# A change to a kernel

A Trainium2 kernel in Tile for eight cores. Each change is traced through the code before it is run; then its result is given, and at the end why.

## The inputs

From the reference program:

~~~python
D_MODEL = 1024
BATCH = 1
SEQ = 2048
DEPTH = 1
GLA_HEADS = 4
GLA_DK = 64
GLA_DV = 128
GLA_GATE_RANK = 16
GLA_GATE_TAU = 16.0
GLA_CHUNK = 64
GLA_QK = GLA_HEADS * GLA_DK
GLA_V = GLA_HEADS * GLA_DV
ATTN_HEADS = 8
ATTN_HEAD_DIM = 64
ATTN_DIM = ATTN_HEADS * ATTN_HEAD_DIM
DILATED_PAIRS = ((128, 1), (512, 4), (2048, 16))
ATTN_BLOCK = 128
MIX_WIDTH = GLA_V + ATTN_DIM
IN_SPLITS = (GLA_QK, GLA_QK, GLA_V, GLA_V, GLA_GATE_RANK, ATTN_DIM, ATTN_DIM, ATTN_DIM)
IN_WIDTH = sum(IN_SPLITS)
D_FF = 2816
CONV_WIDTH = 3
N_MOD = 6
EPS = 1e-6
kernel_name = "hybrid_gla_dilated_attn_convffn_block"
_drawn_inputs = setup_float32
def setup_float32(seed: int = 0) -> dict:
    key = jax.random.key(0)
    ks = jax.random.split(key, 17)
    f32 = jnp.float32
    L = DEPTH
    def nrm(k, shape, scale):
        return jax.random.normal(k, shape, f32) * scale
    return {
        "x": nrm(ks[0], (BATCH, SEQ, D_MODEL), 1.0),
        "c": nrm(ks[1], (BATCH, D_MODEL), 1.0),
        "w_ada": nrm(ks[2], (L, D_MODEL, N_MOD * D_MODEL), 0.5 * D_MODEL ** -0.5),
        "b_ada": nrm(ks[3], (L, N_MOD * D_MODEL), 0.02),
        "norm1_g": 1.0 + nrm(ks[4], (L, D_MODEL), 0.02),
        "w_in": nrm(ks[5], (L, D_MODEL, IN_WIDTH), D_MODEL ** -0.5),
        "gla_w_gate": nrm(ks[6], (L, GLA_GATE_RANK, GLA_QK), GLA_GATE_RANK ** -0.5),
        "gla_b_gate": nrm(ks[7], (L, GLA_QK), 0.02),
        "gla_norm_g": 1.0 + nrm(ks[8], (L, GLA_DV), 0.02),
        "q_norm_g": 1.0 + nrm(ks[9], (L, ATTN_HEAD_DIM), 0.02),
        "k_norm_g": 1.0 + nrm(ks[10], (L, ATTN_HEAD_DIM), 0.02),
        "w_out": nrm(ks[11], (L, MIX_WIDTH, D_MODEL), MIX_WIDTH ** -0.5),
        "norm2_g": 1.0 + nrm(ks[12], (L, D_MODEL), 0.02),
        "w_up": nrm(ks[13], (L, D_MODEL, 2 * D_FF), D_MODEL ** -0.5),
        "conv_w": nrm(ks[14], (L, CONV_WIDTH, 2 * D_FF), CONV_WIDTH ** -0.5),
        "conv_b": nrm(ks[15], (L, 2 * D_FF), 0.02),
        "w_down": nrm(ks[16], (L, D_FF, D_MODEL), D_FF ** -0.5),
    }
def setup_float32(seed=0):
    import zlib
    import numpy as np
    out = dict(_drawn_inputs(seed))
    spreads = {}
    factors = {'norm1_g': 8.0,
     'gla_b_gate': 8.0,
     'gla_norm_g': 8.0,
     'q_norm_g': 8.0,
     'k_norm_g': 8.0,
     'norm2_g': 8.0,
     'conv_b': 8.0}
    for name, (base, spread) in spreads.items():
        noise = np.random.default_rng([zlib.crc32(name.encode()), seed]).standard_normal(out[name].shape)
        drawn = base * np.exp(spread * noise) if base else spread * noise
        out[name] = __import__('jax').numpy.asarray(drawn.astype(out[name].dtype))
    for name, factor in factors.items():
        out[name] = (out[name] * factor).astype(out[name].dtype)
    return out
def setup_inputs():
    return {k: jnp.asarray(v).astype(jnp.bfloat16) for k, v in setup_float32(0).items()}
~~~

## The kernel

This version passes the check below. Parts that the changes do not touch are left out, as marked.

~~~python
import numpy as np
import ml_dtypes
import concourse.bass as bass
from concourse import mybir, dve_ops
from concourse.libnrt import PhysicalAddress, get_dma_mask_from_physical, logical_to_physical_core_id
BF = mybir.dt.bfloat16
F32 = mybir.dt.float32
ALU = mybir.AluOpType
ACT = mybir.ActivationFunctionType
AX = mybir.AxisListType
EPS = 1e-6
NEG = -1e30
DBG = None
GROUPS = [list(range(8))]
DIL = (1, 4, 16)
# ... lines 16 to 18 left out
        "gla_w_gate": (None, None, a4),
        "gla_b_gate": (None, a4),
    }
# ... lines 22 to 35 stand in the diff
            sel[i, r, 4 * (i % 32) + r] = 1.0
    for r in range(16):
        for i in range(128):
            sel[i, 4 + r, 16 * (i % 8) + r] = 1.0
    misc = np.zeros((128, 128 + 4 + 16 + 128 + 256), np.float32)
    misc[:, 0:128] = np.eye(128)
    misc[:, 128:132] = (q[:, None] // 32) == np.arange(4)[None, :]
    misc[:, 132:148] = (q[:, None] // 8) == np.arange(16)[None, :]
    misc[:, 148:276] = q[:, None] <= q[None, :]
    misc[0:64, 276:340] = 1.0 / 64
    misc[0:64, 404 + 64:404 + 128] = 1.0 / 64
    delta = np.zeros((16, 16), np.float32)
# ... lines 48 to 58 stand in the diff
    flag_d = nc.inline_tensor(flag_np, "c_flag")
    pid = nc.partition_id()
    x = ins["x"][0]
# ... lines 62 to 66 left out
    H = slice(64, 128)
    L = slice(0, 64)
    from contextlib import ExitStack
    top = ExitStack()
    with top:
        keep = top.enter_context(tc.sbuf_pool(name="keep", bufs=1, side="left"))
# ... lines 73 to 81 left out
        def bank(dt=F32, shape=None):
            return PS.tile(shape or [128, 512], dt, name="bank")
# ... lines 84 to 94 left out
        misc = keep.tile([128, 532], BF, name="misc")
        ident = misc[:, 0:128]
        wgate = keep.tile([16, 128], BF, name="wgate")
        flag = keep.tile([128, 1], F32, name="flag")
        delta = keep.tile([16, 16], F32, name="delta")
        modT = keep.tile([128, 48], F32, name="modT")
        mod = modT[:]
# ... lines 102 to 127 left out
        epsb = keep.tile([128, 1], F32, name="epsb")
# ... lines 129 to 147 left out
        bias = keep.tile([128, 3], F32, name="bias")
# ... lines 149 to 158 left out
        sqj = [EP.tile([128, 1024], BF, name=f"sqj{a}") for a in range(2)]
        glo = EP.tile([16, 256], BF, name="glo")
        ws = [XP.tile([128, 8, 128], BF, name=f"ws{i}") for i in range(3)]
# ... lines 162 to 168 stand in the diff
        kA = PP.tile([128, 2048], BF, name="kA")
        hO = PP.tile([128, 8, 2, 130], BF, name="gsq")
        kV = PP.tile([128, 16, 4, 128], BF, name="kV")
        Sb = PP.tile([128, 16, 128], BF, name="Sb")
        wr = [PP.tile([128, 4, 512], BF, name=n) for n in ("Asb", "S")]
        coll = ExitStack()
        cc = coll.enter_context(tc.collective(replica_groups=GROUPS, shared_outs=[modT[:, 0:16], XTs[0][:], XTs[1][:], XT1[:], GL[:]], sems=5))
        cps = bank(BF, [128, 1024])
        nc.tensor.transpose(cps[:, 0:8], svA[0:8, :], ident[0:8, 0:8])
        csg = keep.tile([128, 8], F32, name="csg")
        nc.vector.scalar_tensor_tensor(sqj[0][:], xw[:, 0, :], 1.0 / 1024, xw[:, 0, :], ALU.mult, ALU.mult, accum_out=ss[:, 0:1])
        nc.scalar.activation(csg[:], cps[:, 0:8], ACT.Exp, scale=-1.0)
        nc.scalar.activation(ss[:, 0:1], ss[:, 0:1], ACT.Ln, bias=epsb[:])
        nc.scalar.activation(ss[:, 0:1], ss[:, 0:1], ACT.Exp, scale=-0.5)
# ... lines 183 to 198 left out
        inc_m = cc.remote_dma_broadcast_einops(modT[:, 0:16].rearrange("p (r f) -> p r f", r=8), mod2[:], remote_sem=cc.sems[0], repeat="R p f -> S p R f")
        incx = []
        for a in range(2):
# ... lines 202 to 206 left out
            if a == 0:
                for i in range(2):
                    (nc.scalar.copy if i else nc.vector.tensor_copy)(yT[a][:, 4 * i:4 * i + 4, :], tp[:, 4 * i:4 * i + 4, :])
                for i in range(2):
                    incx.append(cc.remote_dma_broadcast_einops(
                        XTs[i][:].rearrange("p r k t -> p r (k t)"), yT[a][:, 4 * i:4 * i + 4, :].rearrange("p k t -> p (k t)"),
                        remote_sem=cc.sems[1 + i], repeat="R p f -> S p R f"))
            else:
                nc.scalar.copy(yT[a][:], tp[:])
                incx.append(cc.remote_dma_broadcast_einops(
                    XT1[:].rearrange("p r k t -> p r (k t)"), yT[a][:].rearrange("p k t -> p (k t)"),
                    remote_sem=cc.sems[3], repeat="R p f -> S p R f"))
# ... lines 219 to 229 left out
        cc.wait_inc(cc.sems[0], inc_m, acquire=[modT[:, 0:16]])
# ... lines 231 to 244 left out
        def vecs():
            tps = bank(BF, [128, 1024])
            nc.tensor.transpose(tps[:, 0:128], sv1[:, :], ident)
            nc.tensor.transpose(tps[:, 128:256], sv2[:, :], ident)
            nc.vector.tensor_copy(vec1[:], tps[:, 0:118])
            nc.vector.tensor_copy(vec2[:], tps[:, 128:128 + 93])
            nc.vector.tensor_scalar(gq[:], vec2[:, 89:90], 0.125, None, ALU.mult)
        def glr():
            gl_ps = bank()
            for k in range(8):
                nc.tensor.matmul(gl_ps[0:16, 0:256], lhsT=wglr[:, k, :], rhs=hO[:, k, :, 2:130], start=k == 0, stop=k == 7)
            nc.scalar.copy(glo[:], gl_ps[0:16, 0:256])
            inc = cc.remote_dma_broadcast_einops(GL[:], glo[:], remote_sem=cc.sems[4], repeat="R p f -> S p R f")
            nc.gpsimd.memset(wv[0:1, 0, 0:1], 0.0)
# ... lines 259 to 265 stand in the diff
            nc.sync.dma_start(out=sel[:], in_=sel_d[:, :, :])
            return inc
        def halo_a():
            nc.vector.scalar_tensor_tensor(yh, xh[:], 1.0 / 1024, xh[:], ALU.mult, ALU.mult, accum_out=ss[0:4, 2:3])
            nc.scalar.activation(ss[0:4, 2:3], ss[0:4, 2:3], ACT.Ln, bias=epsb[0:4, :])
            nc.scalar.activation(ss[0:4, 2:3], ss[0:4, 2:3], ACT.Exp, scale=-0.5)
            nc.vector.tensor_scalar(yh, xh[:], ss[0:4, 2:3], None, ALU.mult)
        def halo():
            tp = bank(BF, [128, 8, 4])
            for k in range(8):
                nc.tensor.transpose(tp[:, k, :], yh[0:4, 128 * k:128 * k + 128], ident[0:4, 0:4])
            nc.vector.tensor_copy(yTh[:], tp[:])
            nc.vector.tensor_tensor(yTh[:], yTh[:], g1[:].unsqueeze(2).to_broadcast([128, 8, 4]), ALU.mult)
# ... lines 279 to 303 left out
        ones = keep.tile([128, 128], BF, name="ones")
        nc.gpsimd.memset(ones[:], 1.0 / 1024)
        cc.wait_inc(cc.sems[4], inc_g, acquire=[GL[:]])
# ... lines 307 to 314 left out
        def bias_v():
# ... lines 316 to 319 left out
            nc.gpsimd.tensor_tensor(ws[2][:], wv[:], g1[:].unsqueeze(2).to_broadcast([128, 8, 128]), ALU.mult)
        def r_proj(m):
            rp = bank()
# ... lines 323 to 327 left out
        AP_ = attn.enter_context(tc.sbuf_pool(name="attn", bufs=1, side="left", reuse_waits="tile"))
        qraw = AP_.tile([128, 2048], F32, name="qraw")
        kraw = AP_.tile([128, 2048], F32, name="kraw")
        vcm = AP_.tile([128, 2048], BF, name="vcm")
        Gt = AP_.tile([128, 2, 2048], BF, name="G")
        G = Gt[:].rearrange("p a b -> p (a b)").bitcast(F32)
# ... lines 334 to 341 stand in the diff
        fx = AP_.tile([128, 16, 15], F32, name="fx")
        fz = keep.tile([128, 16], F32, name="fz")
        def tokview(t, a, g):
# ... lines 345 to 347 left out
        def proj(w, i, dst, a, g):
            if (a, g) == (0, 0) and i < 2:
                pp = pproj["kq"[i]]
            else:
                pp = bank()
                for k in range(8):
                    nc.tensor.matmul(pp[:], lhsT=w[:, k, :], rhs=xt(a, g, k), start=k == 0, stop=k == 7)
            nc.scalar.activation(tokview(dst[:], a, g), r4v(pp[:]), ACT.Identity, bias=bias[:, i:i + 1])
# ... lines 356 to 367 left out
        def gates(j):
            cs = slice(512 * j, 512 * j + 512)
            gp = bank()
# ... lines 371 to 373 left out
        def gates_log(hf):
            cs = slice(1024 * hf, 1024 * hf + 1024)
            nc.scalar.activation(G[H, cs], G[H, cs], ACT.Exp, scale=-1.0)
            nc.scalar.activation(G[H, cs], G[H, cs], ACT.Ln, bias=1.0)
        def gates_scan(j):
            cs = slice(512 * j, 512 * j + 512)
# ... lines 380 to 383 left out
        def gates_sub(j):
            cs = slice(512 * j, 512 * j + 512)
            nc.gpsimd.tensor_tensor(G[H, cs].rearrange("p (c t) -> p c t", t=32), T[H, cs].rearrange("p (c t) -> p c t", t=32),
                                    mid[:, 16 * j:16 * j + 16].unsqueeze(2).to_broadcast([64, 16, 32]), ALU.subtract)
        def gates_exp(hf):
            cs = slice(1024 * hf, 1024 * hf + 1024)
            nc.scalar.activation(kG[H, cs], G[H, cs], ACT.Exp, scale=-1.0 / 16)
            nc.scalar.activation(qG[H, cs], G[H, cs], ACT.Exp, scale=1.0 / 16, bias=ln8[H, :])
        def gates2():
            nc.gpsimd.memset(bst[H, :], 0.0)
            nc.gpsimd.tensor_copy(bst[H, 1:17], T[H, 127:2048:128])
# ... lines 395 to 397 left out
            nc.gpsimd.tensor_tensor(fx[H, :, 6:10], midg, bst[H, 0:16].unsqueeze(2).to_broadcast([64, 16, 4]), ALU.subtract)
            nc.gpsimd.tensor_tensor(fx[H, :, 10:14], bst[H, 1:17].unsqueeze(2).to_broadcast([64, 16, 4]), midg, ALU.subtract)
            nc.gpsimd.memset(fz[H, :], 0.0)
            nc.gpsimd.tensor_tensor(fx[H, :, 14:15], bst[H, 1:17].unsqueeze(2), bst[H, 0:16].unsqueeze(2), ALU.subtract)
        def pass1(di, r, n):
            d = DIL[di]
            b = r * (16 // d) + n
            w = 256 if n else 128
            q0 = r + d * 128 * n
# ... lines 407 to 417 stand in the diff
                    pass1(*lst.pop(0))
        proj_kq(0, 0)
        for i in range(3):
            nc.vector.memset(VA[i][:, :, 64:128], 1.0)
# ... lines 422 to 446 left out
        MIX = keep.tile([128, 2, 8, 130], BF, name="MIX")
        coll2 = ExitStack()
        cc = coll2.enter_context(tc.collective(replica_groups=GROUPS, shared_outs=[modT[:, 16:48], MIX[:]], sems=5))
        inc_m = cc.remote_dma_broadcast_einops(modT[:, 16:48].rearrange("p (r f) -> p r f", r=8), mod4[:], remote_sem=cc.sems[0], repeat="R p f -> S p R f")
        cc.wait_inc(cc.sems[0], inc_m, acquire=[modT[:, 16:48]])
# ... lines 452 to 464 left out
        FW = top.enter_context(tc.sbuf_pool(name="ffw", bufs=1, side="right", reuse_waits="tile"))
# ... lines 466 to 471 left out
        def load_up(u):
# ... lines 473 to 475 left out
            ups.append(t)
# ... lines 477 to 479 left out
        kE, qS = kqE[:, 0, :], kqE[:, 1, :]
# ... lines 481 to 484 left out
        def scaled(dst, src, s, eng):
            for c0 in range(0, 16, 8):
                eng.tensor_tensor(sub4(dst)[:, c0:c0 + 8], sub4(src)[:, c0:c0 + 8], fx[H, c0:c0 + 8, s:s + 4].unsqueeze(3).to_broadcast([64, 8, 4, 32]), ALU.mult)
        FI = {(1, 0): 0, (2, 1): 1, (3, 2): 2, (2, 0): 3, (3, 1): 4, (3, 0): 5}
# ... lines 489 to 502 stand in the diff
            vt = bank(BF, [128, 8, 128])
            for j in range(8):
                b = 8 * hf + j
# ... lines 506 to 520 stand in the diff
            nc.vector.scalar_tensor_tensor(mneg[:], pm[:, 0:16], -1.0, tneg[:], ALU.mult, ALU.min)
        def merge4():
            nc.vector.tensor_copy(mxb[:, 16:32], mx[:, 16:32])
            nc.vector.tensor_tensor(r4[:], mxb[:, 16:32].unsqueeze(2).to_broadcast([128, 16, 4]), misc[:, 128:132].unsqueeze(1).to_broadcast([128, 16, 4]), ALU.mult)
            pm = bank()
            for r in range(4):
                nc.tensor.matmul(pm[:, 0:16], lhsT=sel[:, r, :], rhs=r4[:, 4 * r:4 * r + 4, :], start=r == 0, stop=r == 3)
            nc.vector.tensor_tensor(tneg[:], pm[:, 0:16], mx[:, 0:16], ALU.max)
            nc.vector.tensor_scalar(tneg[:], tneg[:], -1.0, None, ALU.mult)
        mneg = AP_.tile([128, 16], BF, name="mneg")
# ... lines 531 to 549 stand in the diff
        PC = ps2.enter_context(tc.psum_pool(name="psacc", bufs=1, reuse_waits="tile"))
        acc = [PC.tile([128, 512], F32, name=f"acc{i}") for i in range(4)]
# ... lines 552 to 575 stand in the diff
            ap = gbank(F32, [128, 4, 128])
            for c4 in range(4):
                c = 4 * b4 + c4
                for I in range(4):
                    nc.tensor.matmul(ap[:, c4, 32 * I:32 * I + 32], lhsT=kV[:, c, I, :], rhs=qG[:, 128 * c + 32 * I:128 * c + 32 * I + 32], start=True, stop=True)
            nc.vector.tensor_tensor(Asb[:, 4 * b4:4 * b4 + 4, :], ap[:], causal.unsqueeze(1).to_broadcast([128, 4, 128]), ALU.mult)
        def g_out(b4):
            op = gbank(F32, [128, 4, 128])
            for c4 in range(4):
                c = 4 * b4 + c4
                nc.tensor.matmul(op[:, c4, :], lhsT=VG[:, c, :], rhs=Asb[:, c, :], start=c4 == 0, stop=False)
            for c4 in range(4):
                c = 4 * b4 + c4
                nc.tensor.matmul(op[:, c4, :], lhsT=Sb[:, c, :], rhs=qS[:, 128 * c:128 * c + 128], start=False, stop=c4 == 3)
            nc.vector.tensor_copy(send[H, b4 // 2, 4 * (b4 % 2):4 * (b4 % 2) + 4, 2:130], op[H, :, :])
        def send_half(P, a, sem):
            if a == 0:
                nc.gpsimd.memset(send[P, 0, 0, 0:2], 0.0)
            else:
                nc.gpsimd.tensor_copy(send[P, 1, 0, 0:2], send[P, 0, 7, 128:130])
# ... lines 596 to 614 stand in the diff
            for z in range(2):
                nc.vector.tensor_scalar(rs[H, z:8:2, :], rs[H, z:8:2, :], vec2[H, 91 + z:92 + z], None, ALU.mult)
        def g_own_a(a):
# ... lines 618 to 634 stand in the diff
            nc.scalar.activation(lr[L, :], lr[H, :], ACT.Exp, scale=-1.0)
            nc.vector.tensor_tensor(send[L, bk // 2, 4 * (bk % 2):4 * (bk % 2) + 4, 2:130], acc[bk][L, :].rearrange("p (s t) -> p s t", s=4),
                                    lr[L, :].rearrange("p (s t) -> p s t", s=4), ALU.mult)
            if bk == 1:
                send_half(L, 0, 3)
        def pack(blocks):
            cur, tot, res = [], 0, []
            for di, r, n, u0, u1 in blocks:
                w = 128 * (u1 - u0)
                if tot + w > 512:
                    res.append(cur)
                    cur, tot = [], 0
                cur.append((di, r, n, u0, u1, tot))
                tot += w
            res.append(cur)
            return res
# ... lines 651 to 658 stand in the diff
                j = i
# ... lines 660 to 666 stand in the diff
                k0 = r + d * 128 * n
                q0 = k0 + d * 128 * u0
# ... lines 669 to 680 stand in the diff
                    continue
                for u in range(u0, u1):
                    p = pt[:, o + 128 * (u - u0):o + 128 * (u - u0) + 128]
                    if di == 1:
                        nc.tensor.matmul(acc[n + u][:, r:r + 4 * 127 + 1:4], lhsT=vt, rhs=p, start=False, stop=u == 0 and r == 3 and n < 2)
                    else:
                        bk, c0 = (n + u) // 4, 128 * ((n + u) % 4)
                        nc.tensor.matmul(acc[bk][:, c0:c0 + 128], lhsT=vt, rhs=p, start=(n, u) in ((0, 0), (3, 1)), stop=(n, u) in ((11, 0), (14, 1)))
                if di == 1 and r == 3 and n < 2:
# ... lines 690 to 703 stand in the diff
        for args in late:
            pv(*args)
        send_half(L, 1, 4)
# ... lines 707 to 709 left out
        FP = top.enter_context(tc.sbuf_pool(name="ffn", bufs=1, side="right", reuse_waits="tile"))
        P3 = top.enter_context(tc.psum_pool(name="ps3", bufs=1, reuse_waits="tile"))
        wd = FP.tile([128, 22, 1024], BF, name="wd")
# ... lines 713 to 720 left out
        nc.sync.dma_start(out=g2_d[:, :].rearrange("m p -> p m"), in_=mod[:, 40:48])
        nc.sync.dma_start(out=g2b[:], in_=g2_d[:, :].rearrange("m p -> (m p)").unsqueeze(0).to_broadcast([128, 1024]))
        def bank3():
            return P3.tile([128, 512], F32, name="b3", bufs=4)
        x1b = FP.tile([128, 8, 2, 130], BF, name="x1b")
        x1q = FP.tile([128, 8, 2, 130], BF, name="x1q")
        x1r = FP.tile([128, 8, 2, 130], BF, name="x1r")
        g2n = FP.tile([128, 8], F32, name="g2n")
        nc.vector.scalar_tensor_tensor(g2n[:], mod[:, 32:40], 1.0, vec1[:, 16:24], ALU.add, ALU.mult)
        rs2 = FP.tile([128, 2, 130], F32, name="rs2")
        rsb = FP.tile([128, 2, 130], BF, name="rsb")
        h2 = FP.tile([128, 8, 2, 130], BF, name="h2")
        def w_out_half(a, hooks={}):
            for m in range(8):
                hooks.get(m, lambda: None)()
                wp = bank3()
                for k in range(8):
                    nc.tensor.matmul(wp[:, 0:130], lhsT=wout[:, k, 128 * m:128 * m + 128], rhs=MIX[:, a, k, :], start=k == 0, stop=k == 7)
                nc.vector.scalar_tensor_tensor(x1b[:, m, a, :], wp[:, 0:130], mod[:, 16 + m:17 + m], xT[:, m, a, :], ALU.mult, ALU.add)
                if m % 2:
                    nc.scalar.activation(x1q[:, m - 1:m + 1, a, :], x1b[:, m - 1:m + 1, a, :], ACT.Square)
        def norm2_mm(a):
            s2 = bank3()
            for m in range(8):
                nc.tensor.matmul(s2[:, 0:130], lhsT=ones[:], rhs=x1q[:, m, a, :], start=m == 0, stop=m == 7)
            nc.scalar.activation(rs2[:, a, :], s2[:, 0:130], ACT.Ln, bias=epsb[:])
            nc.scalar.activation(rsb[:, a, :], rs2[:, a, :], ACT.Exp, scale=-0.5)
        def norm2(a, halves=(0, 4)):
            for m0 in halves:
                nc.vector.tensor_tensor(x1r[:, m0:m0 + 4, a, :], x1b[:, m0:m0 + 4, a, :], rsb[:, a, :].unsqueeze(1).to_broadcast([128, 4, 130]), ALU.mult)
                for m in range(m0, m0 + 4):
                    if m % 2 == 1:
                        nc.scalar.activation(h2[:, m, a, :], x1r[:, m, a, :], ACT.Identity, bias=mod[:, 24 + m:25 + m], scale=g2n[:, m:m + 1])
                    else:
                        nc.vector.tensor_scalar(h2[:, m, a, :], x1r[:, m, a, :], g2n[:, m:m + 1], mod[:, 24 + m:25 + m], ALU.mult, ALU.add)
            if a == 0 and 4 in halves:
                nc.vector.tensor_scalar(h2[:, :, 0, 0:2], h2[:, :, 0, 0:2], flag[:], None, ALU.mult)
        w_out_half(0)
        w_out_half(1, {1: lambda: norm2_mm(0), 4: lambda: norm2(0, (0,)), 6: lambda: norm2(0, (4,))})
        up0 = [bank3() for _ in range(3)] + [P3.tile([128, 512], F32, name="dn", bufs=3) for _ in range(3)]
        def up_half(i, a):
            for k in range(8):
                nc.tensor.matmul(up0[i][:, 130 * a:130 * a + 130], lhsT=ups[i // 4][:, i % 2, k, 128 * (i % 4 // 2):128 * (i % 4 // 2) + 128], rhs=h2[:, k, a, :], start=k == 0, stop=k == 7)
        up_half(0, 0)
        norm2_mm(1)
        for i in range(1, 6):
            up_half(i, 0)
        norm2(1)
        for i in range(6):
            up_half(i, 1)
        nc.scalar.preload_act_table_set("silu_and_others")
        x1t = FP.tile([128, 2, 1024], BF, name="x1t")
        def x1_rows(a):
            xt_ = P3.tile([128, 8, 128], BF, name="b3", bufs=4)
            for m in range(8):
                nc.tensor.transpose(xt_[:, m, :], x1b[:, m, a, 2:130], ident)
            nc.vector.tensor_copy(x1t[:, a, :], xt_[:].rearrange("p m t -> p (m t)"))
        act = FP.tile([128, 22, 256], BF, name="act")
        def w0(m): return vec1[:, 74 + m:75 + m]
# ... lines 780 to 782 left out
        def gate(j, cv):
            sg = FP.tile([128, 2, 128], BF, name="sg", bufs=4)
            nc.scalar.activation(sg[:], cv[0][:], ACT.Silu)
            nc.gpsimd.tensor_tensor(act[:, j, :].rearrange("p (a t) -> p a t", a=2), sg[:], cv[1][:], ALU.mult)
        prev = None
        for u in range(NU):
            if u in (3, 5):
                x1_rows(u // 4)
            for jj in range(2):
                j = 2 * u + jj
                cv, t0s, uu = [], [], []
                for z in range(2):
                    m = 22 * z + j
                    if 2 * j + z < 6:
                        up = up0[2 * j + z]
                    else:
                        up = bank3()
                        for k in range(8):
                            nc.tensor.matmul(up[:, 0:260], lhsT=ups[u][:, z, k, 128 * jj:128 * jj + 128], rhs=h2[:, k, :, :], start=k == 0, stop=k == 7)
                    up = up[:, 0:260].rearrange("p (a t) -> p a t", a=2)
                    t0 = FP.tile([128, 2, 128], BF, name="t0", bufs=4)
                    t1 = FP.tile([128, 2, 128], BF, name="t1", bufs=4)
                    t2 = FP.tile([128, 2, 128], BF, name="t2", bufs=4)
                    nc.scalar.activation(t0[:], up[:, :, 2:130], ACT.Identity, bias=cb(m), scale=w2(m))
                    nc.vector.scalar_tensor_tensor(t1[:], up[:, :, 1:129], w1(m), t0[:], ALU.mult, ALU.add)
                    nc.vector.scalar_tensor_tensor(t2[:], up[:, :, 0:128], w0(m), t1[:], ALU.mult, ALU.add)
                    cv.append(t2)
                if prev:
                    gate(*prev)
                prev = (j, cv)
        gate(*prev)
        flat = "p a b c -> p (a b c)"
        land = [ups[7 + i][:].rearrange(flat, a=2).rearrange("p (r f) -> p r f", r=8) for i in range(2)]
        halves = [ups[9 + i // 2][:, i % 2, :, :] for i in range(4)]
        pieces = [(0, 0, 512, land[0]), (0, 512, 512, land[1]), *((1, 256 * i, 256, halves[i]) for i in range(4))]
        outv = out.rearrange("(a r p) f -> a p r f", r=8, a=2)
        with tc.collective(replica_groups=GROUPS, shared_outs=[u[:] for u in ups[7:]], sems=len(pieces)) as cc:
            for i, (a, c0, cw, og) in enumerate(pieces):
                dp = P3.tile([128, 512], F32, name="dn", bufs=3)
                for k in range(22):
                    nc.tensor.matmul(dp[:, 0:cw], lhsT=act[:, k, 128 * a:128 * a + 128], rhs=wd[:, k, c0:c0 + cw], start=k == 0, stop=k == 21)
                o1 = FP.tile([128, 512], F32, name="o1", bufs=2)
                ob = FP.tile([128, 512], BF, name="ob", bufs=4)
                nc.vector.tensor_tensor(o1[:, 0:cw], dp[:, 0:cw], g2b[:, c0:c0 + cw], ALU.mult)
                nc.vector.tensor_tensor(ob[:, 0:cw], o1[:, 0:cw], x1t[:, a, c0:c0 + cw], ALU.add)
                for arm in tc.SwitchCoreId([ET.Pool], n=512):
# ... lines 829 to 833 left out
                    cc.remote_dma(og[:, me, :], ob[:, 0:cw], remote_sem=cc.sems[i], pid=dst.pnc, routing_id=dst.rid, dma_engine_mask=sum(1 << e for e in mine))
# ... lines 835 to 838 left out
~~~

## The check

Each version is built for the chip and then run in the instruction-level simulator with its race detector on. The run must end, and the outputs must be finite and agree with the reference within bounds. A version can fail by a data race, a semaphore race, a deadlock, NaN or inf, wrong values, a read of memory that it has not written, or a refusal by the build. The simulator fills memory that was never written with NaN and refuses most reads of bytes that still belong to an earlier tile. Tile gives a tile its slot at its first write; tiles of one tag take their slots in the order in which the code first writes them, while other ready work may be reordered; a deadlock over slots is found when the kernel is built.

## Change 1, to the kernel above

~~~diff
--- before.py
+++ after.py
@@ -22,14 +22,17 @@
 def _consts():
     bf = ml_dtypes.bfloat16
     q = np.arange(128)
-    masks = np.zeros((8, 128, 6, 256), np.float32)
-    for h in range(8):
-        slope = 2.0 ** (-(h + 1))
-        for di, d in enumerate(DIL):
-            rel = q[:, None] + 128 - np.arange(256)[None, :]
-            masks[h, :, di] = np.where((rel >= 0) & (rel <= 128), -slope * d * rel, NEG)
-            relt = np.arange(256)[None, :] - q[:, None]
-            masks[h, :, 3 + di] = np.where((relt >= 0) & (relt <= 128), -slope * d * relt, NEG)
+    rel = q[:, None] + 128 - np.arange(256)[None, :]
+    relt = np.arange(256)[None, :] - q[:, None]
+    masks = np.zeros((128, 2, 256), np.float32)
+    masks[:, 0] = np.where((rel >= 0) & (rel <= 128), 0.0, NEG)
+    masks[:, 1] = np.where((relt >= 0) & (relt <= 128), 0.0, NEG)
+    t = np.arange(2048)
+    slope = 2.0 ** -(np.arange(8.0)[:, None] + 1)
+    alibi = np.ones((8, 2, 4, 2048), np.float32)
+    alibi[:, 0, 0] = slope * (t // 128 * 128)
+    alibi[:, 0, 1] = slope * (t % 128)
+    alibi[:, 1, 2:4] = -alibi[:, 0, 0:2]
     sel = np.zeros((128, 20, 128), np.float32)
     for r in range(4):
         for i in range(128):
@@ -48,11 +51,12 @@
     delta[np.arange(16), np.arange(16)] = 1.0
     flag = np.ones((8, 128, 1), np.float32)
     flag[0] = 0.0
-    return masks.astype(bf), sel.astype(bf), misc.astype(bf), delta.astype(np.float32), flag
+    return masks.astype(bf), alibi.astype(bf), sel.astype(bf), misc.astype(bf), delta.astype(np.float32), flag
 def kernel(tc, ins, outs):
     nc = tc.nc
-    masks_np, sel_np, misc_np, delta_np, flag_np = _consts()
+    masks_np, alibi_np, sel_np, misc_np, delta_np, flag_np = _consts()
     masks_d = nc.inline_tensor(masks_np, "c_masks")
+    alibi_d = nc.inline_tensor(alibi_np, "c_alibi")
     sel_d = nc.inline_tensor(sel_np, "c_sel")
     misc_d = nc.inline_tensor(misc_np, "c_misc")
     delta_d = nc.inline_tensor(delta_np, "c_delta")
@@ -162,7 +166,7 @@
         wks, wqs, wvs = ws
         attn = ExitStack()
         PP = attn.enter_context(tc.sbuf_pool(name="pre", bufs=1, side="left", reuse_waits="tile"))
-        masks = PP.tile([128, 6, 256], BF, name="masks")
+        masks = PP.tile([128, 2, 256], BF, name="masks")
         sel = PP.tile([128, 20, 128], BF, name="sel")
         zer = keep.tile([128, 1], BF, name="zer")
         qA = PP.tile([128, 2048], BF, name="qA")
@@ -259,7 +263,9 @@
             nc.gpsimd.memset(wadb[0:1, 0, 0:1], 0.0)
             nc.sync.dma_start(out=wv[:, :, 0:64], in_=w_in[:, bass.ds(pid * 64 + 2576, 64)].rearrange(ra, p=128))
             nc.sync.dma_start(out=wv[:, :, 64:128], in_=w_in[:, bass.ds(pid * 64 + 512, 64)].rearrange(ra, p=128))
-            nc.sync.dma_start(out=masks[:], in_=masks_d[bass.ds(pid, 1), :, :, :].rearrange("o p m f -> (o p) m f"))
+            nc.sync.dma_start(out=masks[:], in_=masks_d[:, :, :])
+            for z, t in enumerate((kA, qA)):
+                nc.sync.dma_start(out=t[80:84, :], in_=alibi_d[bass.ds(pid, 1), z, :, :].rearrange("o r f -> (o r) f"))
             nc.sync.dma_start(out=wadb[:], in_=w_ada[:, bass.ds(pid * 512 + 2048, 512)].rearrange(ra, p=128))
             for z in range(2):
                 nc.sync.dma_start(out=wr[z][:], in_=w_in[512 * z:512 * z + 512, 1024:1536].rearrange(ra, p=128))
@@ -334,8 +340,8 @@
         T = AP_.tile([128, 2048], F32, name="T")
         qG = AP_.tile([128, 2048], BF, name="qG")
         kG = AP_.tile([128, 2048], BF, name="kG")
-        VA = [AP_.tile([128, 16, 128], BF, name=f"VA{i}") for i in range(3)]
-        VG = AP_.tile([128, 16, 128], BF, name="VG")
+        VA = [AP_.tile([128, 16, 128 if i else 192], BF, name=f"VA{i}") for i in range(3)]
+        VG = VA[0][:, :, 64:192]
         mx = AP_.tile([128, 48], F32, name="mx")
         mxb = AP_.tile([128, 48], BF, name="mxb")
         bst = AP_.tile([128, 17], F32, name="bst")
@@ -407,11 +413,18 @@
             k0 = r + d * 128 * max(n - 1, 0)
             sp = bank()
             nc.tensor.matmul(sp[:, 0:w], lhsT=qA[:, q0:q0 + 127 * d + 1:d], rhs=kA[:, k0:k0 + (w - 1) * d + 1:d], start=True, stop=True)
+            p1max(di, b, sp, w)
+        def p1max(di, b, sp, w):
             junk = AP_.tile([128, 256], BF, name="junk", bufs=2)
-            nc.vector.custom_op(dve_ops.TENSOR_TENSOR_REDUCE_ADD_MAX, out=junk[:, 0:w], in0=sp[:, 0:w], in1=masks[:, di, 256 - w:256],
+            nc.vector.custom_op(dve_ops.TENSOR_TENSOR_REDUCE_ADD_MAX, out=junk[:, 0:w], in0=sp[:, 0:w], in1=masks[:, 0, 256 - w:256],
                                 s0=NEG, s1=1.0, accum_out=mx[:, 16 * di + b:16 * di + b + 1])
         p1q = [[(0, 0, n) for n in range(4 * j, 4 * j + 4)] + [(1, r, j) for r in range(4)] for j in range(4)]
-        p1b = [(2, r, 0) for r in range(16)]
+        def p1b(r0):
+            sp = bank()
+            for r in range(r0, r0 + 4):
+                nc.tensor.matmul(sp[:, 128 * (r - r0):128 * (r - r0) + 128], lhsT=qA[:, r:r + 2033:16], rhs=kA[:, r:r + 2033:16], start=True, stop=True)
+            for r in range(r0, r0 + 4):
+                p1max(2, r, sp[:, 128 * (r - r0):128 * (r - r0) + 128], 128)
         def p1(lst, n):
             for _ in range(n):
                 if lst:
@@ -489,14 +502,26 @@
         k4 = sub4(kG[H, :])
         nc.gpsimd.tensor_tensor(kG[H, :], kraw[H, :], kG[H, :], ALU.mult)
         scaled(kE[H, :], kG[H, :], 10, nc.gpsimd)
-        nc.gpsimd.tensor_tensor(qG[H, :], qraw[H, :], qG[H, :], ALU.mult)
         nc.gpsimd.tensor_copy(fz[H, 1:16].unsqueeze(2), fx[H, 0:15, 14:15])
-        nc.gpsimd.tensor_copy(qraw[H, 1024:2048].rearrange("p (v c) -> p v c", c=16), fz[H, :].unsqueeze(1).to_broadcast([64, 64, 16]))
         for I in range(4):
             nc.gpsimd.tensor_copy(kV[H, :, I, 32 * I:32 * I + 32], k4[:, :, I, :])
         for (I, J), sx in FI.items():
             nc.gpsimd.tensor_tensor(kV[H, :, I, 32 * J:32 * J + 32], k4[:, :, J, :], fx[H, :, sx:sx + 1].to_broadcast([64, 16, 32]), ALU.mult)
-        scaled(qS[H, :], qG[H, :], 6, nc.gpsimd)
+        nc.gpsimd.tensor_copy(kraw[H, 1024:2048].rearrange("p (v c) -> p v c", c=16), fz[H, :].unsqueeze(1).to_broadcast([64, 64, 16]))
+        kT = AP_.tile([128, 16, 128], BF, name="kT")
+        S = PP.tile([128, 64, 16], F32, name="S")
+        def g_kT(hf):
+            ktp = bank(BF, [128, 8, 128])
+            for j in range(8):
+                c = 8 * hf + j
+                nc.tensor.transpose(ktp[:, j, :], kE[:, 128 * c:128 * c + 128], ident)
+            nc.scalar.copy(kT[:, 8 * hf:8 * hf + 8, :], ktp[:])
+        def g_kv(hf):
+            kp = bank()
+            cs = range(8 * hf, min(8 * hf + 8, 15))
+            for c in cs:
+                nc.tensor.matmul(kp[:, 64 * (c % 8):64 * (c % 8) + 64], lhsT=kT[:, c, :], rhs=VG[:, c, 64:128], start=True, stop=True)
+            nc.scalar.copy(S[H, :, cs[0] + 1:cs[-1] + 2], kp[H, 0:64 * len(cs)].rearrange("p (c v) -> p v c", v=64))
         def vtr(di, hf):
             d = DIL[di]
             nb = 16 // d
@@ -506,15 +531,18 @@
                 r, n = b // nb, b % nb
                 s0 = r + d * 128 * n
                 nc.tensor.transpose(vt[:, j, :], vcm[:, s0:s0 + d * 127 + 1:d], ident)
-            nc.scalar.copy(VA[di][:, 8 * hf:8 * hf + 8, 0:64], vt[:, :, 0:64])
-            if di == 0:
-                nc.scalar.copy(VG[:, 8 * hf:8 * hf + 8, :], vt[:])
+            if di:
+                nc.scalar.copy(VA[di][:, 8 * hf:8 * hf + 8, 0:64], vt[:, :, 0:64])
+            else:
+                nc.scalar.copy(VA[0][:, 8 * hf:8 * hf + 8, :].rearrange("p b (z e) -> p b z e", z=3)[:, :, 0:3:2, :], vt[:].rearrange("p b (z e) -> p b z e", z=2))
         r4 = AP_.tile([128, 16, 4], BF, name="r4")
         r16 = AP_.tile([128, 16, 16], BF, name="r16")
         tneg = AP_.tile([128, 16], F32, name="tneg")
         def merge16():
             nc.vector.tensor_copy(mxb[:, 32:48], mx[:, 32:48])
             nc.vector.tensor_tensor(r16[:], mxb[:, 32:48].unsqueeze(2).to_broadcast([128, 16, 16]), misc[:, 132:148].unsqueeze(1).to_broadcast([128, 16, 16]), ALU.mult)
+            vtr(2, 0)
+            vtr(2, 1)
             pm = bank()
             for r in range(16):
                 nc.tensor.matmul(pm[:, 0:16], lhsT=sel[:, 4 + r, :], rhs=r16[:, r, :], start=r == 0, stop=r == 15)
@@ -531,19 +559,24 @@
         for m in range(4):
             p1(p1q[3], 2)
             r_proj(m)
+            nc.vector.tensor_tensor(qG[H, 512 * m:512 * m + 512], qraw[H, 512 * m:512 * m + 512], qG[H, 512 * m:512 * m + 512], ALU.mult)
+        scaled(qS[H, :], qG[H, :], 6, nc.gpsimd)
+        g_kT(0)
+        g_kT(1)
+        nc.vector.memset(S[H, :, 0:1], 0.0)
+        p1b(0)
+        vtr(0, 0)
+        merge4()
+        p1b(4)
+        vtr(0, 1)
+        p1b(8)
+        vtr(1, 0)
+        g_kv(0)
+        p1b(12)
+        vtr(1, 1)
+        g_kv(1)
+        merge16()
         nc.scalar.preload_act_table_set(LNEXP)
-        vtr(0, 0)
-        p1(p1b, 4)
-        vtr(0, 1)
-        merge4()
-        p1(p1b, 4)
-        vtr(1, 0)
-        p1(p1b, 4)
-        vtr(1, 1)
-        p1(p1b, 4)
-        vtr(2, 0)
-        vtr(2, 1)
-        merge16()
         ps_stack.close()
         ps2 = ExitStack()
         PA = ps2.enter_context(tc.psum_pool(name="ps2", bufs=2, reuse_waits="tile"))
@@ -552,24 +585,10 @@
         started = [False] * 4
         def gbank(dt=F32, shape=None):
             return PA.tile(shape or [128, 512], dt, name="gbank")
-        kT = AP_.tile([128, 16, 128], BF, name="kT")
-        S = PP.tile([128, 64, 16], F32, name="S")
         Asb = PP.tile([128, 16, 128], BF, name="Asb")
         causal = misc[:, 148:276]
-        def g_kT(hf):
-            ktp = gbank(BF, [128, 8, 128])
-            for j in range(8):
-                c = 8 * hf + j
-                nc.tensor.transpose(ktp[:, j, :], kE[:, 128 * c:128 * c + 128], ident)
-            nc.scalar.copy(kT[:, 8 * hf:8 * hf + 8, :], ktp[:])
-        def g_kv(hf):
-            kp = gbank()
-            cs = range(8 * hf, min(8 * hf + 8, 15))
-            for c in cs:
-                nc.tensor.matmul(kp[:, 64 * (c % 8):64 * (c % 8) + 64], lhsT=kT[:, c, :], rhs=VG[:, c, 64:128], start=True, stop=True)
-            nc.scalar.copy(S[H, :, cs[0] + 1:cs[-1] + 2], kp[H, 0:64 * len(cs)].rearrange("p (c v) -> p v c", v=64))
         def g_scan(i):
-            nc.vector.tensor_tensor_scan(T[H, 512 * i:512 * i + 512], qraw[H, 1024 + 512 * i:1536 + 512 * i], S[H, 32 * i:32 * i + 32, :].rearrange("p v c -> p (v c)"), 0.0, ALU.mult, ALU.add)
+            nc.vector.tensor_tensor_scan(T[H, 512 * i:512 * i + 512], kraw[H, 1024 + 512 * i:1536 + 512 * i], S[H, 32 * i:32 * i + 32, :].rearrange("p v c -> p (v c)"), 0.0, ALU.mult, ALU.add)
             if i:
                 nc.vector.tensor_copy(Sb[H, :, 64:128], T[H, 0:1024].rearrange("p (v c) -> p c v", c=16))
         def g_scores(b4):
@@ -596,19 +615,17 @@
             nc.gpsimd.tensor_copy(send[P, a, 1:8, 0:2], send[P, a, 0:7, 128:130])
             inc = cc.remote_dma_broadcast_einops(MIX[P, a, :, :], send[P, a, :, :], remote_sem=cc.sems[sem], rearrange="R p S f -> S p R f")
             cc.wait_inc(cc.sems[sem], inc, acquire=[MIX[P, a, :, :]])
-        nc.vector.memset(S[H, :, 0:1], 0.0)
         mtS = AP_.tile([16, 128], BF, name="mtS")
-        g_kT(0)
-        g_kT(1)
         mt = PA.tile([16, 128], BF, name="sbank")
         nc.tensor.transpose(mt[:], mneg[:], ident)
         nc.vector.tensor_copy(mtS[:], mt[:])
-        for c0 in range(0, 16, 4):
+        nc.sync.dma_start(out=qA[84:85, 1024:2048], in_=mtS[8:16, :])
+        for c0 in range(0, 8, 4):
             nc.vector.tensor_tensor(qA[64:80, 128 * c0:128 * c0 + 512].rearrange("p (c t) -> p c t", t=128), mtS[:].unsqueeze(1).to_broadcast([16, 4, 128]),
                                     delta[:, c0:c0 + 4].unsqueeze(2).to_broadcast([16, 4, 128]), ALU.mult)
         gsq = PP.tile([128, 8, 2, 130], BF, name="gsq")
-        grs = qraw[:, 0:1040].rearrange("p (h t) -> p h t", h=4)
-        grb = kT[:].rearrange("p c t -> p (c t)")[:, 0:1040].rearrange("p (h a t) -> p h a t", h=4, a=2)
+        grs = qraw[:, 0:1040].rearrange("p (a h t) -> p a h t", a=2, h=4)
+        grb = kT[:].rearrange("p c t -> p (c t)")[:, 0:1040].rearrange("p (a h t) -> p a h t", a=2, h=4)
         onesg = keep.tile([128, 64], BF, name="onesg")
         nc.gpsimd.memset(onesg[:], 1.0 / 128)
         def g_rs():
@@ -618,17 +635,16 @@
             nc.vector.tensor_tensor(gsq[H, :, a, :], MIX[H, a, :, :], MIX[H, a, :, :], ALU.mult)
         def g_own_r(a):
             nc.vector.tensor_tensor(MIX[H, a, :, :], MIX[H, a, :, :], rs[H, :, 130 * a:130 * a + 130], ALU.mult)
-        def g_own_b(h0):
-            for hd in range(h0, h0 + 2):
+        def g_own_b(a):
+            for h0 in range(0, 4, 2):
                 gp = gbank()
-                for z in range(2):
-                    nc.tensor.matmul(gp[H, 0:260], lhsT=onesg[H, :], rhs=gsq[H, 2 * hd + z, :, :], start=z == 0, stop=z == 1)
-                nc.scalar.activation(grs[H, hd, :], gp[H, 0:260], ACT.Ln, bias=epsb[H, :])
-        def g_own_c():
-            nc.scalar.activation(grb[H, :, :, :].rearrange("p h a t -> p h (a t)"), grs[H, :, :], ACT.Exp, scale=-0.5)
-            for a in range(2):
-                for z in range(2):
-                    nc.vector.tensor_tensor(MIX[H, a, z:8:2, :], MIX[H, a, z:8:2, :], grb[H, :, a, :], ALU.mult)
+                for hd in range(h0, h0 + 2):
+                    for z in range(2):
+                        nc.tensor.matmul(gp[H, 130 * (hd - h0):130 * (hd - h0) + 130], lhsT=onesg[H, :], rhs=gsq[H, 2 * hd + z, a, :], start=z == 0, stop=z == 1)
+                nc.gpsimd.tensor_scalar(grb[H, a, h0:h0 + 2, :].rearrange("p h t -> p (h t)"), gp[H, 0:260], EPS, -0.5, ALU.add, ALU.pow)
+        def g_own_c(a):
+            for z in range(2):
+                nc.vector.tensor_tensor(MIX[H, a, z:8:2, :], MIX[H, a, z:8:2, :], grb[H, a, :, :], ALU.mult)
         def finish(bk):
             lr = AP_.tile([128, 512], F32, name="lr", bufs=2)
             nc.scalar.activation(lr[H, :], acc[bk][H, :], ACT.Ln)
@@ -651,8 +667,8 @@
         groups = (pack([(0, 0, n, 0, 2) for n in range(7)] + [(0, 0, 7, 0, 1)]) + pack([(2, r, 0, 0, 1) for r in range(16)])
                   + pack([(1, r, n, 0, 2 if n < 3 else 1) for n in range(4) for r in range(4)])
                   + pack([(0, 0, 7, 1, 2), (0, 0, 15, 0, 1)] + [(0, 0, n, 0, 2) for n in range(8, 15)]))
-        def qk(bl):
-            sp = PA.tile([128, 512], F32, name="sbank")
+        def qk(bl, name):
+            sp = PA.tile([128, 512], F32, name=name)
             i = 0
             while i < len(bl):
                 di, _, _, u0, u1, o = bl[i]
@@ -660,7 +676,7 @@
                 while j < len(bl) and bl[j][3:5] == (u0, u1):
                     j += 1
                 w = 128 * (u1 - u0)
-                nc.tensor.matmul(sp[:, o:o + w * (j - i)], lhsT=ident, rhs=masks[:, 3 + di, 128 * u0:128 * u1].unsqueeze(1).to_broadcast([128, j - i, w]), start=i == 0, stop=False)
+                nc.tensor.matmul(sp[:, o:o + w * (j - i)], lhsT=ident, rhs=masks[:, 1, 128 * u0:128 * u1].unsqueeze(1).to_broadcast([128, j - i, w]), start=i == 0, stop=False)
                 i = j
             for i, (di, r, n, u0, u1, o) in enumerate(bl):
                 d = DIL[di]
@@ -669,12 +685,12 @@
                 w = 128 * (u1 - u0)
                 nc.tensor.matmul(sp[:, o:o + w], lhsT=kA[:, k0:k0 + 127 * d + 1:d], rhs=qA[:, q0:q0 + (w - 1) * d + 1:d], start=False, stop=i == len(bl) - 1)
             tot = o + w
-            pt = AP_.tile([128, 512], BF, name="pt", bufs=3)
+            pt = AP_.tile([128, 512], BF, name="pt", bufs=5)
             nc.scalar.activation(pt[:, 0:tot], sp[:, 0:tot], ACT.Exp)
             return pt
         def pv(bl, pt):
             for di, r, n, u0, u1, o in bl:
-                vt = VA[di][:, r * (16 // DIL[di]) + n, :]
+                vt = VA[di][:, r * (16 // DIL[di]) + n, 0:128]
                 if di == 2:
                     for bk in range(4):
                         nc.tensor.matmul(acc[bk][:, r:r + 16 * 31 + 1:16], lhsT=vt, rhs=pt[:, o + 32 * bk:o + 32 * bk + 32], start=r == 0 and bk >= 2, stop=False)
@@ -690,14 +706,15 @@
                     finish(n)
                 if di == 0 and n in (11, 14):
                     finish(2 + (n == 14))
-        side = {0: lambda: g_kv(0), 1: lambda: (g_kv(1), g_scan(0)), 2: lambda: (g_scores(0), g_scan(1)), 3: lambda: g_scores(1),
-                4: lambda: (g_scores(2), g_rs()), 5: lambda: (g_scores(3), g_out(0)), 6: lambda: (g_out(1), send_half(H, 0, 1), g_out(2)),
-                7: lambda: (g_out(3), send_half(H, 1, 2)), 8: lambda: (g_own_a(0), g_own_r(0)), 9: lambda: (g_own_a(1), g_own_r(1)), 10: lambda: g_own_b(0),
-                11: lambda: (g_own_b(2), g_own_c())}
+        side = {0: lambda: g_scan(0), 1: lambda: g_scores(1), 2: lambda: g_scan(1), 3: lambda: g_scores(2), 4: g_rs,
+                5: lambda: g_scores(3), 6: lambda: g_out(0), 7: lambda: (g_out(1), send_half(H, 0, 1)), 8: lambda: g_out(2),
+                9: lambda: (g_out(3), send_half(H, 1, 2)), 10: lambda: (g_own_a(0), g_own_r(0)), 12: lambda: g_own_b(0), 13: lambda: (g_own_a(1), g_own_r(1)), 14: lambda: g_own_c(0),
+                16: lambda: g_own_b(1), 18: lambda: g_own_c(1)}
+        g_scores(0)
         late = []
         for i, bl in enumerate(groups):
-            late.append((bl, qk(bl)))
-            if len(late) > 2:
+            late.append((bl, qk(bl, "gbank" if i > 10 and i % 2 else "sbank")))
+            if len(late) > (2 if i < 11 else 3):
                 pv(*late.pop(0))
             if i in side:
                 side[i]()
~~~

### Trace

1. Hunks in order.
 - `_consts`: `masks` becomes [128, 2, 256] without slopes; new `alibi` [8, 2, 4, 2048].
 - `kernel`: one more result unpacked, `alibi_d` declared.
 - PP: `masks` 3072 to 1024 bytes per partition.
 - `glr`: mask load without pid; DMAs into rows 80:84 of `kA`, `qA`.
 - AP_: `VA[0]` 192 wide, `VG` a view of it.
 - `pass1`/`p1max`/`p1b`: mask index 0, four di=2 blocks in one bank.
 - GLA preparation: `qG` product moved to VectorE, `fz` copy to `kraw`, `kT`, `S`, `g_kT`, `g_kv` moved forward onto `bank()`.
 - `vtr`, `merge16`: strided copy; vtr(2, ·) moved inside.
 - Schedule after `r_proj` reordered.
 - ps2 part: definitions removed, `g_scan` reads `kraw`.
 - `mtS`: DMA to row 84 of `qA`, delta loop halved, `grs`/`grb` re-viewed.
 - `g_own_b`/`g_own_c`: per half, with add and pow on GpSimd.
 - `qk`, `pv`: bank name argument, `pt` bufs 5, slice 0:128, new `side` table.

2. Do the alibi rows give the old bias? Rows 80, 81 of `kA` hold slope·(t//128·128) and slope·(t%128), with ones in `qA`. Rows 82, 83 of `kA` hold ones, with the negatives in `qA`. The product is slope·(tk − tq). For d = 16, adjacent positions differ by 16 in t, so the slope·d·rel of the old masks appears. Each entry is a power of two times an integer with at most seven significant bits, exact in bf16. `p1max` uses mask 0 and `qk` mask 1, matching rel and relt. Values hold.

3. Who else writes rows 80:84 of `kA` and `qA`? Their initialisation is among lines left out, so whether a memset of the upper rows precedes the DMA is not printed. The same holds for row 84 of `kA`, which has to be 1 for `qA[84:85, 1024:2048]` to act. The printed lines neither show nor contradict this.

4. `nc.sync.dma_start(out=qA[84:85, 1024:2048], in_=mtS[8:16, :])`: 1024 elements on both sides, [1, 1024] against [8, 128]. Element order agrees: mtS row 8+c goes to block 8+c. Whether the builder takes unequal shapes is not shown. The delta loop now runs c0 = 0 and 4, covering blocks 0 to 7, so each block gets its negated maximum once.

5. Is `VG` complete before use? `vtr(0, hf)` writes z = 0 and 2 of three 64-column pieces: columns 0:64 and 128:192. Columns 64:128 come from `nc.vector.memset(VA[i][:, :, 64:128], 1.0)`. So `VG[:, c, 64:128]` is columns 128:192, the GLA values, and `VG[:, c, 0:64]` is ones. In `g_out` the low output rows become finite sums that nobody reads, since only `op[H, :, :]` is copied. `pv` takes 0:128: values and ones. Closed.

6. Moved block order. `g_kv(0)` covers c = 0..7 after `vtr(0, 0)`; `g_kv(1)` covers c = 8..14 after `vtr(0, 1)`; both follow `g_kT(0)` and `g_kT(1)`. `S` shares its tag with `wr[1]`: 4·512·2 = 4096 bytes against 64·16·4 = 4096. Its first write is the memset after the `r_proj` loop, so if `wr` is read there the reads are already issued. `nc.gpsimd.tensor_copy(kraw[H, 1024:2048]...)` follows the product that reads `kraw[H, :]` on the same tile, and Tile tracks that dependency. `scaled(qS...)` on GpSimd follows the four VectorE products of 512 columns, covering 2048.

7. `p1b(r0)`: r0 = 0, 4, 8, 12 each fill 4·128 = 512 fp32, one bank; each matmul is a single group with start and stop and disjoint columns, read only after completion, so cleared bits do no harm. mx columns 32+r are all written before `merge16`. `merge4` reads columns 0:32, filled by the p1q lists. The order holds.

8. Groups: 4 + 4 + 7 + 4 = 19, indices 0 to 18, so `side` key 18 runs. Group 11 is the first with name gbank, then 13, 15, 17. PSUM: gbank 2, sbank 2, acc 4, eight banks. At i = 12 `g_own_b(0)` takes two gbank slots after group 11's tile, whose only reader is the Exp into `pt`; five `pt` buffers serve at most four waiting groups. No slot cycle shows.

9. SBUF: masks −2048, `VA[0]` +2048, `VG` −4096, `pt` +2048. Net falls, so no space question.

10. The new `g_own_b` instruction: `nc.gpsimd.tensor_scalar(grb[H, a, h0:h0 + 2, :].rearrange("p h t -> p (h t)"), gp[H, 0:260], EPS, -0.5, ALU.add, ALU.pow)`. Where does its input live? `gp = gbank()` returns `PA.tile(...)`, and `PA` is `ps2.enter_context(tc.psum_pool(name="ps2", ...))`. So `gp` is in PSUM. The first trip, a = 0 and h0 = 0, has hd = 0, 1: matmuls write columns 0:130 and 130:260 of `gp`, and the GpSimd instruction reads all 260. The second trip, h0 = 2, does the same, and a = 1 repeats both: four such instructions. The replaced line used `nc.scalar.activation(grs[H, hd, :], gp[H, 0:260], ACT.Ln, ...)`, on an engine with a PSUM read port.

11. Is there a way round in the printed lines? The engine is named as `nc.gpsimd`, not `nc.any`, so no engine choice moves it, and no copy to SBUF stands between. The Trainium skill's PSUM page gives GpSimd neither read nor write access to PSUM, and says such an operand fails the back end's verifier. This one is not closed.

12. Remainder of that hunk. `grb` spans 2·4·130 = 1040 bf16 of `kT`, whose last reader is `g_kv(1)`, done before. `g_own_c(a)` multiplies even and odd planes by [64, 4, 130], shapes agree. `g_own_b(0)` at 12 follows `g_own_a(0)` at 10; `g_own_b(1)` at 16 follows 13. `gsq` [H, :, a, :] is written before its matmuls.

13. Weighing. Steps 3 and 4 leave possibilities resting on unseen lines. Step 10 is certain on every schedule and is met while the instruction is built or verified, before any simulated run. The forecast is a refusal of the build at the GpSimd `tensor_scalar` that reads `gp` in PSUM.

Verdict before the run: the build refuses it (chance of passing: 3 in 100).

### Result

The version was refused by the build.

~~~text
AssertionError: tensor_scalar on nc.gpsimd: op0=add and op1=pow must each be one of bypass, add, subtract, mult, max, min, is_equal, is_gt, is_ge, is_le, is_lt, the Pool engine's TENSOR_SCALAR op set (neuron-cc: NCC_IXCG966 "Instruction engine check failed (Pool)"; a bit-vector op pair is a Vector-engine-only form there, NCC_IBIR766). not_equal and the bit-vector ops run on nc.vector.tensor_scalar; divide, pow, mod and abs_max on neither engine's tensor_scalar
~~~

## Trying a fix

The message refuses the operation pair `op0=add` and `op1=pow` of a `tensor_scalar` on `nc.gpsimd`. The only printed line with that pair is in `g_own_b`, with `EPS, -0.5, ALU.add, ALU.pow`, which change 1 added in place of the Ln and Exp activations. The message puts pow outside `tensor_scalar` on both engines, so naming `nc.vector` would not cure it. Step 10 names the same instruction for another fault: `gp` lies in PSUM, out of GpSimd's reach. A repair has to supply (gp + EPS)^-0.5 on an engine that reads PSUM: Ln with bias `epsb`, then Exp with scale -0.5, both on ScalarE and still per half `a`. `grs`, already re-viewed as (a h t), holds the logarithm. No other printed line uses pow.

~~~diff
--- before.py
+++ after.py
@@ -642,5 +642,6 @@
                     for z in range(2):
                         nc.tensor.matmul(gp[H, 130 * (hd - h0):130 * (hd - h0) + 130], lhsT=onesg[H, :], rhs=gsq[H, 2 * hd + z, a, :], start=z == 0, stop=z == 1)
-                nc.gpsimd.tensor_scalar(grb[H, a, h0:h0 + 2, :].rearrange("p h t -> p (h t)"), gp[H, 0:260], EPS, -0.5, ALU.add, ALU.pow)
+                nc.scalar.activation(grs[H, a, h0:h0 + 2, :].rearrange("p h t -> p (h t)"), gp[H, 0:260], ACT.Ln, bias=epsb[H, :])
+                nc.scalar.activation(grb[H, a, h0:h0 + 2, :].rearrange("p h t -> p (h t)"), grs[H, a, h0:h0 + 2, :].rearrange("p h t -> p (h t)"), ACT.Exp, scale=-0.5)
         def g_own_c(a):
             for z in range(2):
~~~

ScalarE reads the 260 columns of `gp`, and exp(-0.5·ln(v + EPS)) is the wanted root, as in the passing kernel. Each trip fills 260 of the 1040 elements of `grs` and `grb`; the last readers of `qraw` and `kT` come earlier. No tile is added. The risk is what the refusal hid: the fill of rows 80 to 84, the gbank slots shared with `qk`, and the moved blocks. Those look sound, so a pass is likelier than not. Chance of passing: 83 in 100.

The patched version passed the check.

The run confirms that the build accepts the Ln and Exp pair and that the outputs stay within bounds in the simulator; the patched version was not run on a chip. The patch cures the fault for the check. It gives up the move of this arithmetic from ScalarE to GpSimd, keeping the split per half `a` and the rest of change 1. No run tested the PSUM operand alone, since the patch removed both objections together.

## Why change 1 failed

The deciding rule comes from the message: both ops of a GpSimd `tensor_scalar` must be in the Pool engine's set, a test on engine and operators that no order of events alters. Before the change, ScalarE formed the root by two activations, whose functions that set does not govern, and its engine may read PSUM.

On a chip. The build refuses this version, so no program exists and nothing reaches a chip.

The trace in hindsight. The forecast of a refusal at this instruction was right, but by another cause than the one reported: steps 10 and 11 blamed the PSUM input. Step 10 quoted `ALU.add, ALU.pow` and tested only where the input lives, not whether the Pool engine has the ops. The PSUM fault stands by the skill page, though the op check spoke first, and the patched version lacks it. Recounted, the 19 groups of step 8, the 1040 elements of `grb` in step 12 and the four instructions of step 10 hold.

Steps 3 and 4 rested on left-out lines or on unseen behaviour of the builder, and step 6 on an "if" about `wr`. The patched version changes none of those lines, so its pass settles these doubts as far as the check goes.

To carry over. When a change moves arithmetic to a `tensor_scalar` on GpSimd, check both ALU ops against the Pool engine's set as well as the memory of each operand; here either check alone condemned the line.
